# A change to a kernel

A Trainium2 kernel in raw Bass. Each change is traced through the code before it is run; then its result is given, and at the end why.

## The inputs

From the reference program:

~~~python
D_MODEL = 1024
BATCH = 1
SEQ = 256
DEPTH = 2
N_A = DEPTH // 2
N_B = DEPTH - N_A
CONV_W = 3
D_FF = 2816
N_HEADS = 16
N_KV_GROUPS = 4
HPG = N_HEADS // N_KV_GROUPS
HEAD_DIM = 64
CMP_LEN = 32
CMP_STRIDE = 16
CMP_HIDDEN = 128
SLC_LEN = 64
N_SEL = 16
WINDOW = 512
Q_BLOCK = 128
BAND = WINDOW + Q_BLOCK
N_BUCKETS = 32
MAX_DISTANCE = 128
N_KV_SLOTS = 6
EPS = 1e-6
NEG = -1e30
kernel_name = 'yoco_shortconv_nsa_hybrid'
_drawn_inputs = setup_inputs
def setup_inputs(seed: int = 0) -> dict:
    key = jax.random.key(seed)
    k = jax.random.split(key, 20)
    def nrm(kk, shape, scale):
        return jax.random.normal(kk, shape, jnp.float32) * scale
    def gain(kk, shape):
        return 1.0 + 0.02 * jax.random.normal(kk, shape, jnp.float32)
    d, f, hd = D_MODEL, D_FF, N_HEADS * HEAD_DIM
    return {
        'x': nrm(k[0], (BATCH, SEQ, d), 1.0),
        'mix_norm': gain(k[1], (DEPTH, d)),
        'a_w_in': nrm(k[2], (N_A, d, 3 * d), d ** -0.5),
        'a_conv': nrm(k[3], (N_A, CONV_W, d), CONV_W ** -0.5),
        'a_w_out': nrm(k[4], (N_A, d, d), d ** -0.5),
        'ffn_norm': gain(k[5], (DEPTH, d)),
        'ffn_up': nrm(k[6], (DEPTH, d, 2 * f), d ** -0.5),
        'ffn_conv': nrm(k[7], (DEPTH, CONV_W, 2 * f), CONV_W ** -0.5),
        'ffn_down': nrm(k[8], (DEPTH, f, d), f ** -0.5),
        'kv_norm': gain(k[9], (d,)),
        'w_kv': nrm(k[10], (d, N_KV_SLOTS * N_KV_GROUPS * HEAD_DIM), d ** -0.5),
        'cmp_pe': nrm(k[11], (2, CMP_LEN, HEAD_DIM), 0.1),
        'cmp_w1': nrm(k[12], (2, CMP_LEN * HEAD_DIM, CMP_HIDDEN), (CMP_LEN * HEAD_DIM) ** -0.5),
        'cmp_b1': nrm(k[13], (2, CMP_HIDDEN), 0.02),
        'cmp_w2': nrm(k[14], (2, CMP_HIDDEN, HEAD_DIM), CMP_HIDDEN ** -0.5),
        'b_w_qg': nrm(k[15], (N_B, d, hd + 3 * N_HEADS), d ** -0.5),
        'b_w_o': nrm(k[16], (N_B, hd, d), hd ** -0.5),
        'rel_bias': nrm(k[17], (N_BUCKETS, N_HEADS), 0.5),
        'final_norm': gain(k[18], (d,)),
    }
def setup_inputs(seed=0):
    import zlib
    import numpy as np
    out = dict(_drawn_inputs(seed))
    spreads = {}
    factors = {'ffn_norm': 3.358, 'kv_norm': 8.0, 'cmp_pe': 11.04, 'cmp_b1': 47.85, 'final_norm': 8.418}
    for name, (base, spread) in spreads.items():
        noise = np.random.default_rng([zlib.crc32(name.encode()), seed]).standard_normal(out[name].shape)
        drawn = base * np.exp(spread * noise) if base else spread * noise
        out[name] = jnp.asarray(drawn.astype(out[name].dtype))
    for name, factor in factors.items():
        out[name] = (out[name] * factor).astype(out[name].dtype)
    return out
~~~

## The kernel

This version passes the check below. Parts that the changes do not touch are left out, as marked.

~~~python
import math
from contextlib import ExitStack
import numpy as np
import concourse.bass as bass
from concourse import mybir
ALU = mybir.AluOpType
ACT = mybir.ActivationFunctionType
F32 = mybir.dt.float32
F32R = mybir.dt.float32r
P = 128
D = 1024
T = 256
KT = D // P
F = 2816
FU = F // P
AU = D // P
HEADS = 16
GROUPS = 4
HPG = HEADS // GROUPS
HD = 64
CL, CS = 32, 16
NC = (T - CL) // CS + 1
BUCKETS = 32
MAXD = 128
EPS = 1e-6
NEG = -1e30
PW = 1024
PAR = {}
# ... lines 29 to 33 left out
NPAR = _at
GAIN = {"mix0": 0, "ffn0": 1, "kv": 2, "mix1": 3, "ffn1": 4, "final": 5}
B_ORDER = ([("cmp", t) for t in range(4)] + [("key", t) for t in range(4)] + [("val", t) for t in range(4)]
           + [("w1", 0), ("gate", 0), ("w1", 1), ("q", 0), ("w1", 2), ("q", 1), ("w1", 3)] + [("q", t) for t in range(2, 8)]
           + [("o", t) for t in range(8)])
NB = len(B_ORDER)
UP_SLOTS, DOWN_SLOTS = 6, 3
AHEAD = 6
WARM = 18
O_FIRST = B_ORDER.index(("o", 0))
Q_BEFORE = 3
Q_ROUND = {0: 3, 2: 4, 4: 5, 6: 6, 8: 7}
Q_RING = 6
O_ROUND = {HEADS - 1: (0,), HEADS: (1,), HEADS + 1: (2, 3)}
def q_index(t):
    return B_ORDER.index(("q", t))
# ... lines 50 to 59 left out
        used, turns = {}, {}
# ... lines 61 to 70 left out
def bucket_of(dist):
    half = BUCKETS // 2
    if dist < half:
        return dist
    large = half + int(np.float32(np.log(np.float32(dist) / np.float32(half))) / np.float32(math.log(MAXD / half))
                       * np.float32(BUCKETS - half))
    return min(large, BUCKETS - 1)
def one_hot_of_distances():
    hot = np.zeros((BUCKETS + 1, 512), np.float32)
    for m in range(511):
        hot[bucket_of(255 - m) if m <= 255 else BUCKETS, m] = 1.0
    return hot
def build(nc, xT, par, hot, rel, a_up, a_down, f_up, f_down, b_up, b_down, scratch, out):
    piece = plan_pieces()
    ctx = ExitStack()
    with ctx:
        def sb(name, shape, dt=F32):
            return ctx.enter_context(nc.sbuf_tensor(name, shape, dt))
        def sem(name):
            return ctx.enter_context(nc.semaphore(name))
        x = sb("x", [P, KT, T])
        gx = sb("gx", [P, 2, KT * T], F32R)
        gx_hi, gx_lo = (gx[:, n, :].rearrange("p (k t) -> p k t", k=KT) for n in range(2))
# ... lines 94 to 98 left out
        bias = sb("bias", [P, HEADS, T])
        y = sb("y", [P, 2, 16 * 4 * NC], F32R)
        y_hi, y_lo = y[:, 0, :], y[:, 1, :]
        params = sb("params", [P, NPAR])
        rstd = sb("rstd", [P, T])
        sumsq = sb("sumsq", [P, 2, T])
        ones = sb("ones", [P, P])
        ident = sb("ident", [P, P])
        eps = sb("eps", [P, 1])
        vc = sb("vc", [2 * 32, 2, 2 * HD])
        WORK = 8736
        work = sb("work", [P, WORK])
        def part(at, n, rows=P):
            return work[0:rows, at:at + n]
# ... lines 113 to 116 left out
        squares_end = [part(3084 + 512 * b, 512) for b in range(4)]
# ... lines 118 to 125 left out
        HW = 3 * T
# ... lines 127 to 138 left out
        def span(e, n):
            if n < 2:
                return ends_soft[:, e // 2 % 2, n, e % 2, 0:(NC0, NC)[n]]
            at, w = SPANS[n]
            return soft[:, e % 4, at:at + w]
# ... lines 144 to 146 left out
        rstd_t = sb("rstd_t", [P, 4])
        tiny = sb("tiny", [P, 12])
        bank = [ctx.enter_context(nc.psum_tensor(f"bank{i}", [P, 512], F32)) for i in range(8)]
        landed = [sem(f"landed{s}") for s in range(UP_SLOTS + 1)]
        x_landed = [sem(f"x_landed{b}") for b in range(4)]
        par_landed, hot_landed, bias_landed = sem("par_landed"), sem("hot_landed"), sem("bias_landed")
        hi_up, lo_up, used_up = sem("hi_up"), sem("lo_up"), sem("used_up")
        hi_down, lo_down, used_down = sem("hi_down"), sem("lo_down"), sem("used_down")
        scaled, tapped, convolved, silued, y_done, y_hi_done, y_lo_done = (
            {s: sem(f"{n}_{s}") for s in ("a", "f0", "f1")}
            for n in ("scaled", "tapped", "convolved", "silued", "y_done", "y_hi_done", "y_lo_done"))
        acc_done, x_new = sem("acc_done"), sem("x_new")
        gx_hi_done, gx_lo_done = sem("gx_hi_done"), sem("gx_lo_done")
        gq_hi_done, gq_lo_done = sem("gq_hi_done"), sem("gq_lo_done")
        squared, summed, norm_summed = sem("squared"), sem("summed"), sem("norm_summed")
        deviated, rstd_done, padded = sem("deviated"), sem("rstd_done"), sem("padded")
# ... lines 163 to 169 left out
        cmp_mm, cmp_done = sem("cmp_mm"), sem("cmp_done")
        scored, biased, exped = sem("scored"), sem("biased"), sem("exped")
        recipd, weighted, normed, normed_far = sem("recipd"), sem("weighted"), sem("normed"), sem("normed_far")
        turned0, turned1, probs0, probs1 = sem("turned0"), sem("turned1"), sem("probs0"), sem("probs1")
        headed, o_hi_done, o_lo_done = sem("headed"), sem("o_hi_done"), sem("o_lo_done")
        zeroed = sem("zeroed")
        x_gained, x_far_gained = sem("x_gained"), sem("x_far_gained")
        out_done, out_far_done, stored = sem("out_done"), sem("out_far_done"), sem("stored")
        NORM = {"a": 0, "f0": 1, "b": 2, "f1": 3, "end": 4}
        GAIN_OF = {"a": "mix0", "f0": "ffn0", "b": "kv", "f1": "ffn1"}
        LAST_PIECE = {"f0": (used_down, piece[("a", "down", AU - 1, 0)]["n"]), "b": (used_down, piece[("f0", "down", FU - 1, 0)]["n"]),
                      "f1": (used_up, piece[("b", "up", NB - 1, 0)]["n"]), "end": (used_down, piece[("f1", "down", FU - 1, 0)]["n"])}
        RSTD_AT = {"a": 2, "f0": 3, "b": 5, "f1": 6, "end": 7}
        def looped(i):
            return not isinstance(i, int)
        ROUNDS = 6
        def gain(name, kt):
            at = PAR["gains"] + GAIN[name] * KT + kt
            return params[:, at:at + 1]
        def tap(st, c, i, k, ring, which):
            if st == "a":
                at = PAR["a_taps"] + 3 * k + which + 3 * ring * i
            else:
                at = PAR["f_taps"] + 3 * ((int(st[1]) * 2 + c) * FU + k) + which + 3 * ring * i
            return params[:, bass.ds(at, 1)]
        def gains_end(eng, queue, tiles, done):
            for kt in tiles:
                queue.wait_ge(squared, 4 * NORM["end"] + kt // 2 + 1)
                eng.tensor_scalar(x[:, kt, :], x[:, kt, :], gain("final", kt), None, ALU.mult).then_inc(done, 1)
        def piece_of(st, kind, k, c):
            return piece[(st, kind, k, c)]
        def before(q, st, kind):
            if st[0] == "f" and kind == "down":
                return max(-1 if q["prev"] is None else q["prev"], q["n"] - DOWN_SLOTS)
            return q["prev"]
        def stride(st, kind):
            return {"a": {"up": 6, "down": 2}}.get(st, {"up": 6, "down": 3})[kind]
        blocks = [y[:], gx[:, :, 0:16 * 4 * NC]]
        hidden = [bank[6], bank[3]]
        def pair_bank(b):
            return bank[b // 2 % 3][:, b % 2 * T:(b % 2 + 1) * T]
        ACC = {"a": 4, "f0": 4, "b": 0, "f1": 0}
        UP = {"a": 0, "f0": 0, "f1": 4}
        NORM_BANK = {"a": 3, "f0": 3, "b": 3, "f1": 7, "end": 7}
        ACC_BEFORE = {"f0": ACC["a"], "b": ACC["f0"], "f1": ACC["b"], "end": ACC["f1"]}
        def q_bank(t):
            return bank[{0: 1, 1: 0, 2: 2}.get(t, 7)][:, 0:T]
        block = ctx.enter_context(nc.Block())
        @block.sync
        def _(sp):
# ... lines 220 to 238 left out
            def ups(st, k, i=0):
                for c in range(3 if st == "a" else 2):
                    load(st, "up", k, c, i)
            def b_pieces(first, last):
                for b in range(first, last):
                    load("b", "up", b, 0)
            def x_tiles(b):
                sp.dma_start(x[:, 2 * b:2 * b + 2, :], xT[:, 2 * b:2 * b + 2, :]).then_inc(x_landed[b], 16)
# ... lines 247 to 264 left out
            ups("f0", 0)
            load("a", "down", AU - 2, 0)
            ups("f0", 1)
# ... lines 268 to 281 left out
                    b_pieces(4, 6)
                load(st, "down", FU - 1, 0)
                if st == "f0":
                    b_pieces(6, NB)
                    ups("f1", 0)
                    ups("f1", 1)
            for b in range(4):
                sp.wait_ge(*((out_done, b + 1) if b < 3 else (out_far_done, 1)))
                sp.dma_start(out[:, 2 * b:2 * b + 2, :], x[:, 2 * b:2 * b + 2, :]).then_inc(stored, 16)
            sp.wait_ge(stored, 64)
        @block.gpsimd
        def _(pool):
            nc.gpsimd.memset(ones[:], 1.0).then_inc(consts_done, 1)
            nc.gpsimd.memset(ident[:], 0.0).then_inc(consts_done, 1)
            nc.gpsimd.memset(eps[:], EPS).then_inc(consts_done, 1)
            nc.gpsimd.memset(rowmask[:], 1.0).then_inc(consts_done, 1)
            pool.wait_ge(consts_done, 4)
            nc.gpsimd.affine_select(out=ident[:], in_=ident[:], compare_op=ALU.not_equal, fill=1.0, base=0,
                                    pattern=[[-1, P]], channel_multiplier=1).then_inc(consts_done, 1)
            nc.gpsimd.affine_select(out=rowmask[:], in_=rowmask[:], compare_op=ALU.is_ge, fill=0.0, base=P - CL,
                                    pattern=[[0, 1]], channel_multiplier=-1).then_inc(consts_done, 1)
            nc.gpsimd.memset(vc[:], 0.0).then_inc(consts_done, 1)
            def norm(st):
                k = NORM[st]
                for b in range(1, 3):
                    pool.wait_ge(squared, 4 * k + b + 1)
                    if b > 1:
                        pool.wait_ge(summed, 2 * k + 1)
                    total = sumsq[:].rearrange("p h t -> p (h t)")
                    nc.gpsimd.tensor_tensor(total, total, squares[:, b % 2, :], ALU.add).then_inc(summed, 1)
            def pads(n):
                nc.gpsimd.memset(shifted[:, :, :, 0:2], 0.0).then_inc(padded, 1)
            def rest(st, kind, k, c):
                q = piece_of(st, kind, k, c)
                hi, lo = (hi_up, lo_up) if kind == "up" else (hi_down, lo_down)
                pool.wait_ge(hi, q["n"] + 1)
                pool.wait_ge(lo, q["n"])
                nc.gpsimd.tensor_tensor(w_lo[:, q["slot"], :], staged[:, min(q["slot"], UP_SLOTS), :],
                                        w_hi[:, q["slot"], :].bitcast(F32), ALU.subtract).then_inc(lo, 1)
# ... lines 321 to 333 left out
            for j in range(2):
# ... lines 335 to 343 left out
                nc.gpsimd.tensor_tensor(blocks[j][:, 1, :], block_in, blocks[j][:, 0, :].bitcast(F32),
                                        ALU.subtract).then_inc(block_lo_done, 1)
            pool.wait_ge(block_lo_done, 2)
            for r in range(2):
                nc.gpsimd.memset(ends_soft[:, r, 0, :, NC0:32], 0.0).then_inc(zeroed, 1)
                nc.gpsimd.memset(ends_soft[:, r, 1, :, NC:32], 0.0).then_inc(zeroed, 1)
            for e in range(HEADS):
                pool.wait_ge(weighted, e + 1)
                for n in NARROW:
                    q = nc.gpsimd.tensor_scalar(span(e, n), span(e, n), stats[:, e % 3, 12 + n:13 + n], None, ALU.mult)
                q.then_inc(normed, 1)
            pool.wait_ge(headed, HEADS // 2)
            pads(1)
            rest("f1", "up", 1, 1)
            norm("f1")
            rest("f1", "down", FU - 1, 0)
            gains_end(nc.gpsimd, pool, range(KT - 2, KT), x_far_gained)
            pool.wait_ge(x_far_gained, 2)
            pool.wait_ge(rstd_done, RSTD_AT["end"])
            nc.gpsimd.tensor_tensor(x[:, 6:8, :], x[:, 6:8, :], rstd[:].unsqueeze(1).to_broadcast([P, 2, T]),
                                    ALU.mult).then_inc(out_far_done, 1)
        @block.scalar
        def _(act):
            preloads = []
            def preload(func):
                n = len(preloads)
                preloads.append(func)
                nc.scalar.activation(tiny[:, n:n + 1], eps[:], func)
            act.wait_ge(consts_done, 3)
            preload(ACT.Copy)
            def lead(st, kind, k, c, i=0):
                q = piece_of(st, kind, k, c)
                move = stride(st, kind) * i
                s = min(q["slot"], UP_SLOTS)
                hi, used = (hi_up, used_up) if kind == "up" else (hi_down, used_down)
                if kind == "up":
                    act.wait_ge(landed[s], 16 * q["turn"] + 16 * i)
                else:
                    act.wait_ge(landed[s], 16 * (q["n"] + 1) + 16 * move)
                last = before(q, st, kind)
                if last is not None and last >= 0:
                    act.wait_ge(used, last + 1 + move)
                n = 8 * 3 * HEADS if st == "b" and B_ORDER[k][0] == "gate" else PW
                nc.scalar.activation(w_hi[:, q["slot"], 0:n], staged[:, s, 0:n], ACT.Copy).then_inc(hi, 1)
            def norm(st, between=(), meanwhile=()):
                k = NORM[st]
                def leads(b):
                    for kt in (2 * b, 2 * b + 1):
                        nc.scalar.activation(gx_hi[:, kt, :], x[:, kt, :], ACT.Copy,
                                             scale=gain(GAIN_OF[st], kt)).then_inc(gx_hi_done, 1)
                if st == "a":
                    act.wait_ge(par_landed, 16)
                    for b in range(4):
                        act.wait_ge(x_landed[b], 16)
                        leads(b)
                        if b == 1:
                            lead("a", "up", 0, 0)
                    for q in between:
                        lead(*q)
                if st == "end":
                    preload(ACT.Sqrt)
                for b in range(4):
                    if st != "a":
                        act.wait_ge(x_new, 4 * (k - 1) + b + 1)
                    if st not in ("a", "end"):
                        leads(b)
                    if st == "end":
                        dst = squares_end[b]
                    elif b == 0:
                        dst = sumsq[:].rearrange("p h t -> p (h t)")
                    else:
                        if b == 3:
                            act.wait_ge(summed, 2 * k + 1)
                        dst = squares[:, b % 2, :]
                    nc.scalar.activation(dst, x[:, 2 * b:2 * b + 2, :].rearrange("p k t -> p (k t)"),
                                         ACT.Square).then_inc(squared, 1)
                if st != "end":
                    preload(ACT.Sqrt)
                for q in meanwhile:
                    lead(*q)
                act.wait_ge(norm_summed, k + 1)
                q = nc.scalar.activation(deviation, bank[NORM_BANK[st]][:, 0:T], ACT.Sqrt, bias=eps[:], scale=1.0 / D)
                if st == "b":
                    q = nc.scalar.activation(rstd_t[:, 2:4], bank[NORM_BANK[st]][:, T:T + 2], ACT.Sqrt, bias=eps[:], scale=1.0 / D)
                q.then_inc(deviated, 1)
                if st[0] == "f":
                    preload(ACT.Silu)
            def step(st, k, ahead, i=0):
                ring = 2 if st == "a" else 3
                r = k % ring
                u = k + ring * i
                early, middle, late = ahead
                for q in early:
                    lead(*q)
                for c in range(1 if st == "a" else 2):
                    if c == 0:
                        act.wait_ge(scaled[st], u + 1)
                    nc.scalar.activation(conv[:, r, c, :], shifted[:, r, c, 2:2 + T], ACT.Copy,
                                         scale=tap(st, c, i, k, ring, 2)).then_inc(tapped[st], 1)
                for q in middle:
                    lead(*q)
                if st != "a":
                    act.wait_ge(convolved[st], 4 * u + 3)
                    nc.scalar.activation(conv[:, r, 0, :], conv[:, r, 0, :], ACT.Silu).then_inc(silued[st], 1)
                act.wait_ge(y_done[st], u + 1)
                q = piece_of(st, "down", k, 0)
                back = {"a": 2, "f0": 3, "f1": 3}[st]
                if k >= back or looped(i):
                    act.wait_ge(used_down, q["n"] - back + 1 + stride(st, "down") * i)
                nc.scalar.activation(y_hi[:, r * T:(r + 1) * T], conv[:, r, 1, :], ACT.Copy).then_inc(y_hi_done[st], 1)
                for q in late:
                    lead(*q)
            def stage(st, nxt):
                if st == "a":
                    step(st, 0, AHEAD_A(0))
                    step(st, 1, AHEAD_A(1))
                    with act.Fori(0, 2) as i:
                        for k in (2, 3):
                            step(st, k, AHEAD_A(k, i), i)
                    step(st, AU - 2, ([("a", "down", AU - 2, 0)] + nxt[0:1], nxt[1:2], nxt[2:3] + [("a", "down", AU - 1, 0)]))
                    step(st, AU - 1, ([], [], nxt[3:]))
                else:
                    step(st, 0, ([], [], [(st, "down", 1, 0)]))
                    with act.Fori(0, ROUNDS) as i:
                        for k in (1, 2, 3):
                            step(st, k, AHEAD_F(st, k, i), i)
                    early, middle, late = AHEAD_F(st, FU - 3)
                    step(st, FU - 3, (early, middle, late + nxt[0:1]))
                    step(st, FU - 2, (nxt[1:2], nxt[2:3], [(st, "down", FU - 1, 0)]))
                    step(st, FU - 1, ([], [], nxt[3:]))
# ... lines 474 to 480 left out
            UB = piece[("b", "up", 0, 0)]["n"]
# ... lines 482 to 506 left out
            for e in range(HEADS + 4):
# ... lines 508 to 520 left out
                if 2 <= e < HEADS + 2:
                    h = e - 2
                    act.wait_ge(turned0, h + 1)
                    if h >= 2:
                        act.wait_ge(headed, h // 2)
                    nc.scalar.activation(probsT[:, h % 2, 0:512], bank[4][:], ACT.Copy).then_inc(probs0, 1)
                if e in Q_ROUND:
                    lead("b", "up", q_index(Q_ROUND[e]) + AHEAD, 0)
            for q in WHILE_O:
                lead(*q)
            norm("f1", meanwhile=SOON("f1"))
            stage("f1", [])
            norm("end")
        @block.vector
        def _(dve):
            def rest(st, kind, k, c, i=0):
                q = piece_of(st, kind, k, c)
                move = stride(st, kind) * i
                s = min(q["slot"], UP_SLOTS)
                hi, lo = (hi_up, lo_up) if kind == "up" else (hi_down, lo_down)
                dve.wait_ge(hi, q["n"] + 1 + move)
                if (st, kind, k, c) in AFTER_POOL and not looped(i):
                    dve.wait_ge(lo, q["n"])
                n = 8 * 3 * HEADS if st == "b" and B_ORDER[k][0] == "gate" else PW
                nc.vector.tensor_tensor(w_lo[:, q["slot"], 0:n], staged[:, s, 0:n], w_hi[:, q["slot"], 0:n].bitcast(F32),
                                        ALU.subtract).then_inc(lo, 1)
            def norm(st, between=(), meanwhile=()):
                k = NORM[st]
                def residual(b):
                    if b < 3:
                        dve.wait_ge(acc_done, 3 * (k - 1) + b + 1)
                    else:
                        done, n = LAST_PIECE[st]
                        dve.wait_ge(done, n + 1)
                    xb = x[:, 2 * b:2 * b + 2, :].rearrange("p k t -> p (k t)")
                    nc.vector.tensor_tensor(xb, xb, bank[ACC_BEFORE[st] + b][:], ALU.add).then_inc(x_new, 1)
                if st != "a":
                    residual(0)
                    residual(1)
                for b in range(4):
                    if st != "end":
                        for kt in (2 * b, 2 * b + 1):
                            dve.wait_ge(gx_hi_done, 8 * k + kt + 1)
                            if st == "a":
                                dve.wait_ge(par_landed, 16)
                                dve.wait_ge(x_landed[b], 16)
                            nc.vector.scalar_tensor_tensor(gx_lo[:, kt, :], x[:, kt, :], gain(GAIN_OF[st], kt),
                                                           gx_hi[:, kt, :].bitcast(F32), ALU.mult, ALU.subtract).then_inc(gx_lo_done, 1)
                    if st == "a" and b == 1:
                        rest("a", "up", 0, 0)
                    if st != "a" and b < 2:
                        residual(b + 2)
                if st == "end":
                    gains_end(nc.vector, dve, range(KT - 2), x_gained)
                for q in (*between, *meanwhile):
                    rest(*q)
                dve.wait_ge(deviated, k + 1)
                nc.vector.reciprocal(rstd[:], deviation).then_inc(rstd_done, 1)
                if st == "a":
                    dve.wait_ge(rstd_done, 1)
                    nc.vector.tensor_tensor(rstd2, rstd[:], rstd[:], ALU.mult).then_inc(rstd_done, 1)
                elif st == "b":
                    nc.vector.reciprocal(rstd_t[:, 0:2], rstd_t[:, 2:4]).then_inc(rstd_done, 1)
                dve.wait_ge(rstd_done, RSTD_AT[st])
            def step(st, k, ahead, i=0):
                ring = 2 if st == "a" else 3
                r = k % ring
                u = k + ring * i
                early, middle, late = ahead
                last = piece_of(st, "up", k, 2 if st == "a" else 1)
                dve.wait_ge(used_up, last["n"] + 1 + stride(st, "up") * i)
                if st == "a":
                    nc.vector.tensor_tensor(shifted[:, r, 1, 2:2 + T], bank[2 * r][:, 0:T], rstd[:], ALU.mult)
                    nc.vector.tensor_tensor(conv[:, r, 1, :], bank[2 * r][:, T:2 * T], rstd2, ALU.mult).then_inc(convolved[st], 1)
                    dve.wait_ge(convolved[st], 3 * u + 1)
                    nc.vector.tensor_tensor(shifted[:, r, 0, 2:2 + T], bank[2 * r + 1][:, 0:T], conv[:, r, 1, :],
                                            ALU.mult).then_inc(scaled[st], 1)
                    halves, per, off = 1, 3, 1
                else:
                    nc.vector.tensor_tensor(shifted[:, r, :, 2:2 + T], bank[UP[st] + r][:].rearrange("p (c t) -> p c t", c=2),
                                            rstd[:].unsqueeze(1).to_broadcast([P, 2, T]), ALU.mult).then_inc(scaled[st], 1)
                    halves, per, off = 2, 4, 0
                for q in early:
                    rest(*q)
                for c in range(halves):
                    dve.wait_ge(tapped[st], halves * u + c + 1)
                    nc.vector.scalar_tensor_tensor(conv[:, r, c, :], shifted[:, r, c, 1:1 + T], tap(st, c, i, k, ring, 1),
                                                   conv[:, r, c, :], ALU.mult, ALU.add).then_inc(convolved[st], 1)
                for c in range(halves):
                    dve.wait_ge(convolved[st], per * u + off + c + 1)
                    nc.vector.scalar_tensor_tensor(conv[:, r, c, :], shifted[:, r, c, 0:T], tap(st, c, i, k, ring, 0),
                                                   conv[:, r, c, :], ALU.mult, ALU.add).then_inc(convolved[st], 1)
                for q in middle:
                    rest(*q)
                dve.wait_ge(convolved[st], per * u + per)
                if st == "a":
                    nc.vector.tensor_tensor(conv[:, r, 1, :], conv[:, r, 0, :], shifted[:, r, 1, 2:2 + T],
                                            ALU.mult).then_inc(y_done[st], 1)
                else:
                    dve.wait_ge(silued[st], u + 1)
                    nc.vector.tensor_tensor(conv[:, r, 1, :], conv[:, r, 0, :], conv[:, r, 1, :],
                                            ALU.mult).then_inc(y_done[st], 1)
                dve.wait_ge(y_hi_done[st], u + 1)
                nc.vector.tensor_tensor(y_lo[:, r * T:(r + 1) * T], conv[:, r, 1, :], y_hi[:, r * T:(r + 1) * T].bitcast(F32),
                                        ALU.subtract).then_inc(y_lo_done[st], 1)
                for q in late:
                    rest(*q)
            def stage(st, nxt):
                if st == "a":
                    step(st, 0, AHEAD_A(0))
                    step(st, 1, AHEAD_A(1))
                    with dve.Fori(0, 2) as i:
                        for k in (2, 3):
                            step(st, k, AHEAD_A(k, i), i)
                    step(st, AU - 2, ([("a", "down", AU - 2, 0)] + nxt[0:1], nxt[1:2], nxt[2:3]))
                    step(st, AU - 1, NOTHING)
                else:
                    step(st, 0, ([], [], [(st, "down", 1, 0)]))
                    with dve.Fori(0, ROUNDS) as i:
                        for k in (1, 2, 3):
                            step(st, k, AHEAD_F(st, k, i), i)
                    early, middle, late = AHEAD_F(st, FU - 3)
                    step(st, FU - 3, (early, middle, late + nxt[0:1]))
                    step(st, FU - 2, (nxt[1:2], nxt[2:3], []))
                    step(st, FU - 1, NOTHING)
# ... lines 646 to 654 left out
            UB = piece[("b", "up", 0, 0)]["n"]
            def query(t):
                dve.wait_ge(used_up, UB + q_index(t) + 1)
                nc.vector.scalar_tensor_tensor(backwards(qT[:, t % Q_RING, :]), q_bank(t).rearrange("p (k t) -> p k t", k=2), HD ** -0.5,
                                               rstd[:].rearrange("p (k t) -> p k t", k=2), ALU.mult, ALU.mult).then_inc(b_evacuated, 1)
# ... lines 660 to 777 left out
                    q.then_inc(probs1, 1)
            for q in WHILE_O[:-1]:
                rest(*q)
            norm("f1", meanwhile=SOON("f1"))
            dve.wait_ge(padded, 2)
            stage("f1", [])
            norm("end")
            dve.wait_ge(x_gained, KT - 2)
            for b in range(3):
                nc.vector.tensor_tensor(x[:, 2 * b:2 * b + 2, :], x[:, 2 * b:2 * b + 2, :],
                                        rstd[:].unsqueeze(1).to_broadcast([P, 2, T]), ALU.mult).then_inc(out_done, 1)
        @block.tensor
        def _(pe):
            def three(out_ap, whi, wlo, xhi, xlo, start, stop):
                nc.tensor.matmul(out_ap, whi, xhi, start=start, stop=False, skip_group_check=True)
                nc.tensor.matmul(out_ap, whi, xlo, start=False, stop=False, skip_group_check=True)
                return nc.tensor.matmul(out_ap, wlo, xhi, start=False, stop=stop, skip_group_check=True)
            def product(q, dst, xh, xl, first, move=0, fresh=None, hi_sem=None):
                s = q["slot"]
                pe.wait_ge(lo_up, q["n"] + 1 + move)
                for kt in range(KT):
                    if fresh is not None:
                        pe.wait_ge(fresh, hi_sem + kt + 1)
                    mm = three(dst, w_hi[:, s, kt * P:kt * P + P], w_lo[:, s, kt * P:kt * P + P],
                               xh[:, kt, :], xl[:, kt, :], first and kt == 0, kt == KT - 1)
                mm.then_inc(used_up, 1)
            def up_place(st, k, c):
                if st == "a":
                    b, half = 2 * (k % 2) + c // 2, c % 2
                else:
                    b, half = UP[st] + k % 3, c
                return bank[b][:, half * T:(half + 1) * T], half == 0
            def up(st, k, i=0):
                fresh = (gx_lo_done, 8 * NORM[st]) if k == 0 else (None, None)
                ring = 2 if st == "a" else 3
                if k >= ring:
                    pe.wait_ge(scaled[st], k - ring + 1 + ring * i)
                move = stride(st, "up") * i
                for c in range(3 if st == "a" else 2):
                    dst, first = up_place(st, k, c)
                    product(piece_of(st, "up", k, c), dst, gx_hi, gx_lo, first, move, *fresh)
            def together(st, todo):
                for q, dst, first in todo:
                    pe.wait_ge(lo_up, q["n"] + 1)
                for kt in range(KT):
                    pe.wait_ge(gx_lo_done, 8 * NORM[st] + kt + 1)
                    if kt == KT - 1:
                        norm(st)
                    for q, dst, first in todo:
                        s = q["slot"]
                        mm = three(dst, w_hi[:, s, kt * P:kt * P + P], w_lo[:, s, kt * P:kt * P + P], gx_hi[:, kt, :],
                                   gx_lo[:, kt, :], first and kt == 0, kt == KT - 1)
                        if kt == KT - 1:
                            mm.then_inc(used_up, 1)
            def share(acc, first, last, s, yh, yl):
                for m in range(KT):
                    mm = three(bank[acc + m // 2][:, (m % 2) * T:(m % 2 + 1) * T], w_hi[:, s, m * P:m * P + P],
                               w_lo[:, s, m * P:m * P + P], yh, yl, first and m % 2 == 0, last)
                    if last and m in (1, 3, 5):
                        mm.then_inc(acc_done, 1)
                return mm
            def down(st, k, i=0):
                ring = 2 if st == "a" else 3
                r = k % ring
                q = piece_of(st, "down", k, 0)
                pe.wait_ge(y_lo_done[st], k + 1 + ring * i)
                pe.wait_ge(lo_down, q["n"] + 1 + stride(st, "down") * i)
                first = not looped(i) and k == 0
                last = not looped(i) and k == (AU if st == "a" else FU) - 1
                share(ACC[st], first, last, q["slot"], y_hi[:, r * T:(r + 1) * T], y_lo[:, r * T:(r + 1) * T]).then_inc(used_down, 1)
            def norm(st):
                k = NORM[st]
                if st == "end":
                    for b in range(4):
                        pe.wait_ge(squared, 4 * k + b + 1)
                        for h in range(2):
                            mm = nc.tensor.matmul(bank[NORM_BANK[st]][:, 0:T], ones[:], squares_end[b][:, h * T:h * T + T],
                                                  start=(b, h) == (0, 0), stop=(b, h) == (3, 1), skip_group_check=True)
                    mm.then_inc(norm_summed, 1)
                    return
                pe.wait_ge(summed, 2 * k + 2)
                pe.wait_ge(squared, 4 * k + 4)
                if k == 0:
                    pe.wait_ge(consts_done, 6)
                parts = [sumsq[:, 0, :], sumsq[:, 1, :], squares[:, 1, 0:T], squares[:, 1, T:2 * T]]
                for h, sq in enumerate(parts):
                    mm = nc.tensor.matmul(bank[NORM_BANK[st]][:, 0:T], ones[:], sq, start=h == 0, stop=h == 3, skip_group_check=True)
                if st == "b":
                    for t in range(2):
                        for h, sq in enumerate(parts):
                            mm = nc.tensor.matmul(bank[NORM_BANK[st]][:, T + t:T + t + 1], sq[:, t * P:t * P + P], ones[:, 0:1],
                                                  start=False, stop=h == 3, skip_group_check=True)
                mm.then_inc(norm_summed, 1)
            def stage(st):
                if st == "a":
                    up(st, 0)
                    norm(st)
                    pe.wait_ge(hot_landed, 32)
                    pe.wait_ge(table_done, 1)
                    nc.tensor.matmul(bank[4][0:HEADS, 0:384], table_sb, hot_sb[:, 0:384], start=True, stop=True).then_inc(rows_done, 1)
                    pe.wait_ge(deviated, 1)
                    up(st, 1)
                    for k in (2, 3):
                        up(st, k)
                        down(st, k - 2)
                    with pe.Fori(1, AU // 2 - 1) as i:
                        for k in (2, 3):
                            up(st, k, i)
                            down(st, k - 2, i)
                    down(st, AU - 2)
                    down(st, AU - 1)
                else:
                    together(st, [(piece_of(st, "up", k, c), *up_place(st, k, c)) for k in range(2) for c in range(2)])
                    up(st, 2)
                    down(st, 0)
                    with pe.Fori(0, ROUNDS) as i:
                        for k in (3, 4, 5):
                            up(st, k, i)
                            down(st, k - 2, i)
                    up(st, FU - 1)
                    for k in range(FU - 3, FU):
                        down(st, k)
            pe.wait_ge(consts_done, 1)
            for n in range(WARM):
                nc.tensor.matmul(bank[5][:, 0:P], ones[:], ones[:], start=True, stop=True)
            stage("a")
            stage("f0")
            UB = piece[("b", "up", 0, 0)]["n"]
            def queries(t):
                if t == 3:
                    pe.wait_ge(gate_done, 1)
                elif t > 3:
                    pe.wait_ge(b_evacuated, 8 + t)
                product(piece_of("b", "up", q_index(t), 0), q_bank(t), gq_hi, gq_lo, True)
            def compressed():
                pe.wait_ge(hidden_done, 1)
                hid = gelu[:, 4, :]
                w2 = params[:, PAR["w2"]:PAR["w2"] + 2 * HD]
                nc.tensor.matmul(bank[6][0:HD, 128:188], w2[:, 0:HD], hid[:, 0:60], start=True, stop=True)
                for g in range(GROUPS):
                    at = 32 * (g % 2)
                    mm = nc.tensor.matmul(bank[6][at:at + NC, 256 + HD * g:256 + HD * g + HD], hid[:, 60 + NC * g:60 + NC * g + NC],
                                          w2[:, HD:2 * HD], start=True, stop=True)
                mm.then_inc(cmp_mm, 1)
# ... lines 922 to 1026 left out
            def project(i):
                if i == 0:
                    pe.wait_ge(biased, HEADS)
                pe.wait_ge(o_lo_done, i + 1)
                q = piece_of("b", "up", O_FIRST + i, 0)
                pe.wait_ge(lo_up, q["n"] + 1)
                share(ACC["b"], i == 0, i == 7, q["slot"], gx_hi[:, i, :], gx_lo[:, i, :]).then_inc(used_up, 1)
# ... lines 1034 to 1044 left out
                    scores((e + 1) // 2)
                for i in O_ROUND.get(e, ()):
                    project(i)
            for i in range(sum(map(len, O_ROUND.values())), 8):
                project(i)
            stage("f1")
            norm("end")
SPANS = [None, None, (0, P), (P, T), (P + T, P), (2 * P + T, T)]
NARROW, WIDE = (0, 1, 2, 4), (3, 5)
def head_of(e):
    i, p = e // 2, e % 2
    return (2 * (i // HPG) + p) * HPG + i % HPG
def backwards(ap):
    return ap.rearrange("p (k t) -> p k t", k=2)[:, :, ::-1]
NOTHING = ([], [], [])
AFTER_POOL = {("f0", "down", 0, 0), ("f0", "up", 2, 0), ("b", "up", 4, 0), ("f1", "down", 0, 0), ("f1", "up", 2, 0)}
def UPS(st, k, i=0):
    return [(st, "up", k, c, i) for c in range(3 if st == "a" else 2)]
def B_PIECES(a, b):
    return [("b", "up", k, 0) for k in range(a, b)]
def AHEAD_A(k, i=0):
    up = UPS("a", k + 2, i)
    return up[:1], up[1:], [("a", "down", k, 0, i)]
def AHEAD_F(st, k, i=0):
    up = UPS(st, k + 2, i)
    return up[:1], up[1:], [(st, "down", k + 1, 0, i)]
def SOON(st):
    return [(st, "down", 0, 0)] + UPS(st, 2)
WHILE_O = B_PIECES(NB - 2, NB) + UPS("f1", 0) + UPS("f1", 1)
def kernel(x, mix_norm, a_w_in, a_conv, a_w_out, ffn_norm, ffn_up, ffn_conv, ffn_down, kv_norm, w_kv, cmp_pe,
# ... lines 1075 to 1078 left out
    tiles = lambda w, n: c(np.asarray(w).reshape(KT, P, n, P).transpose(2, 1, 0, 3)).reshape(n, P, PW)
# ... lines 1080 to 1109 left out
    args = [nc.dram_tensor(f"in_{k}", v.shape, F32, kind="ExternalInput").ap() for k, v in arrays.items()]
    scratch = nc.dram_tensor("bias_rows", [HEADS, 384], F32, kind="Internal").ap()
    out = nc.dram_tensor("out", (P, KT, T), F32, kind="ExternalOutput").ap()
# ... lines 1113 to 1116 left out
~~~

## The check

Each version is built for the chip and then run in the instruction-level simulator with its race detector on. The run must end, and the outputs must be finite and agree with the reference within bounds. A version can fail by a data race, a semaphore race, a deadlock, NaN or inf, wrong values, a read of memory that it has not written, or a refusal by the build. The simulator fills memory that was never written with NaN and refuses most reads of bytes that still belong to an earlier tile.

## Change 1, to the kernel above

~~~diff
--- before.py
+++ after.py
@@ -173,7 +173,7 @@
         turned0, turned1, probs0, probs1 = sem("turned0"), sem("turned1"), sem("probs0"), sem("probs1")
         headed, o_hi_done, o_lo_done = sem("headed"), sem("o_hi_done"), sem("o_lo_done")
         zeroed = sem("zeroed")
-        x_gained, x_far_gained = sem("x_gained"), sem("x_far_gained")
+        x_gained, rstd_copied = sem("x_gained"), sem("rstd_copied")
         out_done, out_far_done, stored = sem("out_done"), sem("out_far_done"), sem("stored")
         NORM = {"a": 0, "f0": 1, "b": 2, "f1": 3, "end": 4}
         GAIN_OF = {"a": "mix0", "f0": "ffn0", "b": "kv", "f1": "ffn1"}
@@ -192,10 +192,6 @@
             else:
                 at = PAR["f_taps"] + 3 * ((int(st[1]) * 2 + c) * FU + k) + which + 3 * ring * i
             return params[:, bass.ds(at, 1)]
-        def gains_end(eng, queue, tiles, done):
-            for kt in tiles:
-                queue.wait_ge(squared, 4 * NORM["end"] + kt // 2 + 1)
-                eng.tensor_scalar(x[:, kt, :], x[:, kt, :], gain("final", kt), None, ALU.mult).then_inc(done, 1)
         def piece_of(st, kind, k, c):
             return piece[(st, kind, k, c)]
         def before(q, st, kind):
@@ -285,8 +281,11 @@
                     b_pieces(6, NB)
                     ups("f1", 0)
                     ups("f1", 1)
-            for b in range(4):
-                sp.wait_ge(*((out_done, b + 1) if b < 3 else (out_far_done, 1)))
+            for n, b in enumerate((1, 2, 0, 3)):
+                if b:
+                    sp.wait_ge(out_done, b)
+                else:
+                    sp.wait_ge(out_far_done, 1)
                 sp.dma_start(out[:, 2 * b:2 * b + 2, :], x[:, 2 * b:2 * b + 2, :]).then_inc(stored, 16)
             sp.wait_ge(stored, 64)
         @block.gpsimd
@@ -357,10 +356,11 @@
             rest("f1", "up", 1, 1)
             norm("f1")
             rest("f1", "down", FU - 1, 0)
-            gains_end(nc.gpsimd, pool, range(KT - 2, KT), x_far_gained)
-            pool.wait_ge(x_far_gained, 2)
-            pool.wait_ge(rstd_done, RSTD_AT["end"])
-            nc.gpsimd.tensor_tensor(x[:, 6:8, :], x[:, 6:8, :], rstd[:].unsqueeze(1).to_broadcast([P, 2, T]),
+            pool.wait_ge(squared, 4 * NORM["end"] + 2)
+            nc.gpsimd.tensor_tensor(squares_end[0], squares_end[0], squares_end[1], ALU.add).then_inc(summed, 1)
+            pool.wait_ge(x_gained, KT)
+            pool.wait_ge(rstd_copied, 1)
+            nc.gpsimd.tensor_tensor(x[:, 0:2, :], x[:, 0:2, :], rstd[:].unsqueeze(1).to_broadcast([P, 2, T]),
                                     ALU.mult).then_inc(out_far_done, 1)
         @block.scalar
         def _(act):
@@ -400,16 +400,12 @@
                             lead("a", "up", 0, 0)
                     for q in between:
                         lead(*q)
-                if st == "end":
-                    preload(ACT.Sqrt)
                 for b in range(4):
                     if st != "a":
                         act.wait_ge(x_new, 4 * (k - 1) + b + 1)
-                    if st not in ("a", "end"):
+                    if st != "a":
                         leads(b)
-                    if st == "end":
-                        dst = squares_end[b]
-                    elif b == 0:
+                    if b == 0:
                         dst = sumsq[:].rearrange("p h t -> p (h t)")
                     else:
                         if b == 3:
@@ -417,8 +413,7 @@
                         dst = squares[:, b % 2, :]
                     nc.scalar.activation(dst, x[:, 2 * b:2 * b + 2, :].rearrange("p k t -> p (k t)"),
                                          ACT.Square).then_inc(squared, 1)
-                if st != "end":
-                    preload(ACT.Sqrt)
+                preload(ACT.Sqrt)
                 for q in meanwhile:
                     lead(*q)
                 act.wait_ge(norm_summed, k + 1)
@@ -428,6 +423,17 @@
                 q.then_inc(deviated, 1)
                 if st[0] == "f":
                     preload(ACT.Silu)
+            def norm_end():
+                k = NORM["end"]
+                for b in range(3):
+                    act.wait_ge(x_new, 4 * (k - 1) + b + 1)
+                    nc.scalar.activation(squares_end[b], x[:, 2 * b:2 * b + 2, :].rearrange("p k t -> p (k t)"),
+                                         ACT.Square).then_inc(squared, 1)
+                for h in range(2):
+                    act.wait_ge(x_new, 4 * (k - 1) + 4 + h)
+                    nc.scalar.activation(squares_end[3][:, h * T:h * T + T], x[:, 6 + h, :], ACT.Square).then_inc(squared, 1)
+                act.wait_ge(rstd_done, RSTD_AT["end"])
+                nc.scalar.activation(rstd[:], bank[4][:, 0:T], ACT.Copy).then_inc(rstd_copied, 1)
             def step(st, k, ahead, i=0):
                 ring = 2 if st == "a" else 3
                 r = k % ring
@@ -530,7 +536,7 @@
                 lead(*q)
             norm("f1", meanwhile=SOON("f1"))
             stage("f1", [])
-            norm("end")
+            norm_end()
         @block.vector
         def _(dve):
             def rest(st, kind, k, c, i=0):
@@ -558,20 +564,17 @@
                     residual(0)
                     residual(1)
                 for b in range(4):
-                    if st != "end":
-                        for kt in (2 * b, 2 * b + 1):
-                            dve.wait_ge(gx_hi_done, 8 * k + kt + 1)
-                            if st == "a":
-                                dve.wait_ge(par_landed, 16)
-                                dve.wait_ge(x_landed[b], 16)
-                            nc.vector.scalar_tensor_tensor(gx_lo[:, kt, :], x[:, kt, :], gain(GAIN_OF[st], kt),
-                                                           gx_hi[:, kt, :].bitcast(F32), ALU.mult, ALU.subtract).then_inc(gx_lo_done, 1)
+                    for kt in (2 * b, 2 * b + 1):
+                        dve.wait_ge(gx_hi_done, 8 * k + kt + 1)
+                        if st == "a":
+                            dve.wait_ge(par_landed, 16)
+                            dve.wait_ge(x_landed[b], 16)
+                        nc.vector.scalar_tensor_tensor(gx_lo[:, kt, :], x[:, kt, :], gain(GAIN_OF[st], kt),
+                                                       gx_hi[:, kt, :].bitcast(F32), ALU.mult, ALU.subtract).then_inc(gx_lo_done, 1)
                     if st == "a" and b == 1:
                         rest("a", "up", 0, 0)
                     if st != "a" and b < 2:
                         residual(b + 2)
-                if st == "end":
-                    gains_end(nc.vector, dve, range(KT - 2), x_gained)
                 for q in (*between, *meanwhile):
                     rest(*q)
                 dve.wait_ge(deviated, k + 1)
@@ -582,6 +585,29 @@
                 elif st == "b":
                     nc.vector.reciprocal(rstd_t[:, 0:2], rstd_t[:, 2:4]).then_inc(rstd_done, 1)
                 dve.wait_ge(rstd_done, RSTD_AT[st])
+            def norm_end():
+                k = NORM["end"]
+                for b in range(3):
+                    dve.wait_ge(acc_done, 3 * (k - 1) + b + 1)
+                    xb = x[:, 2 * b:2 * b + 2, :].rearrange("p k t -> p (k t)")
+                    nc.vector.tensor_tensor(xb, xb, bank[ACC_BEFORE["end"] + b][:], ALU.add).then_inc(x_new, 1)
+                done, n = LAST_PIECE["end"]
+                dve.wait_ge(done, n + 1)
+                for h in range(2):
+                    nc.vector.tensor_tensor(x[:, 6 + h, :], x[:, 6 + h, :], bank[ACC_BEFORE["end"] + 3][:, h * T:h * T + T],
+                                            ALU.add).then_inc(x_new, 1)
+                for kt in range(KT):
+                    dve.wait_ge(squared, 4 * k + min(kt // 2, 3) + 1 + (kt == 7))
+                    nc.vector.tensor_scalar(x[:, kt, :], x[:, kt, :], gain("final", kt), None, ALU.mult).then_inc(x_gained, 1)
+                dve.wait_ge(norm_summed, k + 1)
+                nc.vector.tensor_scalar(bank[4][:, 0:T], bank[NORM_BANK["end"]][:, 0:T], 1.0 / D, None, ALU.mult).then_inc(deviated, 1)
+                dve.wait_ge(deviated, k + 1)
+                nc.vector.tensor_scalar(bank[4][:, 0:T], bank[4][:, 0:T], EPS, -0.5, ALU.add, ALU.mult).then_inc(rstd_done, 1)
+                dve.wait_ge(rstd_done, RSTD_AT["end"])
+                dve.wait_ge(x_gained, KT)
+                for b in range(1, 4):
+                    nc.vector.tensor_tensor(x[:, 2 * b:2 * b + 2, :], x[:, 2 * b:2 * b + 2, :],
+                                            bank[4][:, 0:T].unsqueeze(1).to_broadcast([P, 2, T]), ALU.mult).then_inc(out_done, 1)
             def step(st, k, ahead, i=0):
                 ring = 2 if st == "a" else 3
                 r = k % ring
@@ -781,11 +807,7 @@
             norm("f1", meanwhile=SOON("f1"))
             dve.wait_ge(padded, 2)
             stage("f1", [])
-            norm("end")
-            dve.wait_ge(x_gained, KT - 2)
-            for b in range(3):
-                nc.vector.tensor_tensor(x[:, 2 * b:2 * b + 2, :], x[:, 2 * b:2 * b + 2, :],
-                                        rstd[:].unsqueeze(1).to_broadcast([P, 2, T]), ALU.mult).then_inc(out_done, 1)
+            norm_end()
         @block.tensor
         def _(pe):
             def three(out_ap, whi, wlo, xhi, xlo, start, stop):
@@ -829,8 +851,8 @@
                                    gx_lo[:, kt, :], first and kt == 0, kt == KT - 1)
                         if kt == KT - 1:
                             mm.then_inc(used_up, 1)
-            def share(acc, first, last, s, yh, yl):
-                for m in range(KT):
+            def share(acc, first, last, s, yh, yl, tiles=range(KT)):
+                for m in tiles:
                     mm = three(bank[acc + m // 2][:, (m % 2) * T:(m % 2 + 1) * T], w_hi[:, s, m * P:m * P + P],
                                w_lo[:, s, m * P:m * P + P], yh, yl, first and m % 2 == 0, last)
                     if last and m in (1, 3, 5):
@@ -845,16 +867,33 @@
                 first = not looped(i) and k == 0
                 last = not looped(i) and k == (AU if st == "a" else FU) - 1
                 share(ACC[st], first, last, q["slot"], y_hi[:, r * T:(r + 1) * T], y_lo[:, r * T:(r + 1) * T]).then_inc(used_down, 1)
+            def last_downs():
+                turns = [(FU - 2, range(0, 5)), (FU - 1, range(0, 2)), (FU - 1, range(2, 4)), (FU - 2, range(5, 6)),
+                         (FU - 1, range(4, 6)), (FU - 2, range(6, 8)), (FU - 1, range(6, 8))]
+                for k, tiles in turns:
+                    r = k % 3
+                    q = piece_of("f1", "down", k, 0)
+                    if tiles[0] == 0:
+                        pe.wait_ge(y_lo_done["f1"], k + 1)
+                        pe.wait_ge(lo_down, q["n"] + 1)
+                    mm = share(ACC["f1"], False, k == FU - 1, q["slot"], y_hi[:, r * T:(r + 1) * T], y_lo[:, r * T:(r + 1) * T], tiles)
+                    if tiles[-1] == 7:
+                        mm.then_inc(used_down, 1)
+            def norm_end():
+                k = NORM["end"]
+                total = bank[NORM_BANK["end"]][:, 0:T]
+                pe.wait_ge(squared, 4 * k + 3)
+                for h in range(2):
+                    nc.tensor.matmul(total, ones[:], squares_end[2][:, h * T:h * T + T], start=h == 0, stop=False, skip_group_check=True)
+                pe.wait_ge(summed, 9)
+                for h in range(2):
+                    nc.tensor.matmul(total, ones[:], squares_end[0][:, h * T:h * T + T], start=False, stop=False, skip_group_check=True)
+                for h in range(2):
+                    pe.wait_ge(squared, 4 * k + 4 + h)
+                    mm = nc.tensor.matmul(total, ones[:], squares_end[3][:, h * T:h * T + T], start=False, stop=h == 1, skip_group_check=True)
+                mm.then_inc(norm_summed, 1)
             def norm(st):
                 k = NORM[st]
-                if st == "end":
-                    for b in range(4):
-                        pe.wait_ge(squared, 4 * k + b + 1)
-                        for h in range(2):
-                            mm = nc.tensor.matmul(bank[NORM_BANK[st]][:, 0:T], ones[:], squares_end[b][:, h * T:h * T + T],
-                                                  start=(b, h) == (0, 0), stop=(b, h) == (3, 1), skip_group_check=True)
-                    mm.then_inc(norm_summed, 1)
-                    return
                 pe.wait_ge(summed, 2 * k + 2)
                 pe.wait_ge(squared, 4 * k + 4)
                 if k == 0:
@@ -895,8 +934,12 @@
                             up(st, k, i)
                             down(st, k - 2, i)
                     up(st, FU - 1)
-                    for k in range(FU - 3, FU):
-                        down(st, k)
+                    down(st, FU - 3)
+                    if st == "f0":
+                        down(st, FU - 2)
+                        down(st, FU - 1)
+                    else:
+                        last_downs()
             pe.wait_ge(consts_done, 1)
             for n in range(WARM):
                 nc.tensor.matmul(bank[5][:, 0:P], ones[:], ones[:], start=True, stop=True)
@@ -1048,7 +1091,7 @@
             for i in range(sum(map(len, O_ROUND.values())), 8):
                 project(i)
             stage("f1")
-            norm("end")
+            norm_end()
 SPANS = [None, None, (0, P), (P, T), (P + T, P), (2 * P + T, T)]
 NARROW, WIDE = (0, 1, 2, 4), (3, 5)
 def head_of(e):
~~~

### Trace

**Step 1. Hunks.**
- Semaphores: `x_far_gained` goes, `rstd_copied` arrives; `gains_end` is deleted.
- SP: output blocks are stored in order 1, 2, 0, 3, on `out_done` or `out_far_done`.
- Pool: adds `squares_end[0] += squares_end[1]` (increments `summed`); its final multiply moves from `x[:, 6:8]` to `x[:, 0:2]`.
- ACT: `norm` loses its end branches; new `norm_end` squares four blocks, the last in halves, then copies `bank[4]` to `rstd`.
- DVE: `norm` loses its end branches; new `norm_end` does residuals, eight gains, the reciprocal root in `bank[4]`, and three multiplies.
- PE: `share` takes `tiles`; new `last_downs` and `norm_end`; stage f1 calls `last_downs`.

**Step 2. `last_downs`: is each accumulation complete when announced?** FU = 22, so FU-2 = 20 and FU-1 = 21.
- The turns are: 20 on tiles 0-4; 21 on 0,1; 21 on 2,3; 20 on 5; 21 on 4,5; 20 on 6,7; 21 on 6,7.
- Every tile receives both pieces once. `acc_done` fires for k = 21 at m = 1, 3, 5, each after both pieces of its bank, giving 10, 11, 12.
- DVE waits `3 * (k - 1) + b + 1` = 10, 11, 12 with k = 4.
- `first` is False throughout, so no start flag clears bits. Moving tiles of the same sums is only reordering.
- `used_down` rises for piece 20, then piece 21, as before.

Both input waits (`y_lo_done`, `lo_down`) fire on the turns with `tiles[0] == 0`, which are the first turns of 20 and of 21.

**Step 3. Could waiting for y of 21 before finishing 20 deadlock?** ACT's step 21 needs `used_down >= q["n"] - 3 + 1`, which is met when piece 18 is done. Its weight lead uses `max(prev, n - DOWN_SLOTS)`, where n-3 is again piece 18. The value of `prev` comes from `plan_pieces`, partly left out. Since `before` combines it with n-3 for the three-slot down ring, the printed lines show no need for piece 20. No cycle appears.

**Step 4. Residual counts and banks.** `x_new` stands at 12 after f0, b and f1. DVE adds three blocks (13, 14, 15) and two halves (16, 17). ACT waits 13, 14, 15, then `12 + 4 + h` = 16, 17.
- Blocks 0-2 read banks 0-2 after their last matmul. PE's next writes are in later banks.
- Bank 3 is read after `used_down` reaches `n + 1`, when all tiles are done.

These accesses are ordered.

**Step 5. `squared` and the gains.** Four earlier norms give 16; `norm_end` gives 17, 18, 19, 20, 21. Pool waits 18, covering blocks 0 and 1. PE waits 19 for block 2, then 20 and 21 for the halves.
- DVE's gain wait is 17, 17, 18, 18, 19, 19, 20 for kt 0-6, and for kt 7 `16 + 3 + 1 + 1` = 21.
- So each in-place gain follows ACT's square of that tile.

The removed `gains_end` waits have a counterpart here.

**Step 6. Pool's sum.** `summed` is 8 after four norms of two increments, then 9; PE waits 9 before reading `squares_end[0]`. `squares_end[1]` is read only by Pool. The four blocks start at 3084 + 512b and are disjoint. What else occupies those columns is partly left out. The printed timing is that ACT's first write follows `x_new` 13, after PE has consumed y of 21 and so after the vector steps ended. Pool touches only SBUF, which is legal.

**Step 7. Bank 7 matmuls.** The first uses `start=h == 0`, which clears the bits of the bank; the other five accumulate, and the last stops. The six products cover block 2, blocks 0+1 and block 3, so the total is the full sum of squares. `norm_summed` becomes 5, and DVE waits `k + 1` = 5. The old reader of bank 7, ACT's f1 deviation, precedes ACT's new squares and is reported through `deviated`, which DVE waited on.

**Step 8. Is `bank[4]` free?** Stage f1's up places are banks 4 + k % 3, and k = 21 lands in bank 4. DVE's step 21 reads it after `used_up`, and the y chain of that step finishes before `acc_done`. DVE then writes fp32 from one PSUM input, legal on both counts. The in-place second instruction waits `deviated` 5, so its read is ordered. The tail multiply has one PSUM input and one SBUF input, also legal.

**Step 9. What do the two instructions compute?** First: `bank[4] = bank[7] * (1/D)`, the mean square m. Second: `tensor_scalar(bank[4], bank[4], EPS, -0.5, ALU.add, ALU.mult)`.
- In the operand order of `(scalar1, scalar2, op0, op1)`, this yields (m + EPS) times -0.5.
- The removed path took Sqrt of (sum/D + eps) and then `reciprocal`, which is (m + EPS) to the power -0.5.
- For m = 4 the old factor is 0.5 and the new one is -2. For m = 1 they are 1 and -0.5.

The sign alone is wrong for every positive m. Does a later instruction repair it? The next users are `nc.scalar.activation(rstd[:], bank[4][:, 0:T], ACT.Copy)` and the three DVE multiplies, all using the value as it stands. Nothing takes a root or reciprocal. All of `out` becomes finite and of opposite sign.

**Step 10. Tail order.** `rstd_done` goes 6 to 7, and ACT, DVE and Pool chains hang on it. ACT's write of `rstd` follows DVE's last read in step 21 through that semaphore. Pool waits `rstd_copied` 1 and `x_gained` 8 before `x[:, 0:2]`; DVE waits `x_gained` 8 before blocks 1-3. Stores wait `out_done` 1 and 2, `out_far_done` 1, `out_done` 3, matching blocks 1, 2, 0, 3. No missing increment is found.

**Step 11. Is bank 4 shared by two engines?** After `rstd_done` 7, ACT copies bank 4 while DVE may read it for block 1. The Trainium skill's PSUM page says even two reads of one bank × quadrant by different engines can collide on the chip. The values have no write between them, so no ordinary data race exists. Whether the check's detector counts two reads is not stated; their overlap depends on timing, since `x_gained` is usually already full.

**Step 12. Weighing.** Semaphore counts, accumulation and buffer order close in steps 2 to 8 and 10. The read overlap on bank 4 is possible but uncertain as a reported fault. The arithmetic of step 9 is wrong on every schedule: the output carries -0.5(m + EPS) in place of the inverse root. The forecast is a run that ends with finite values far from the reference. The change is a complete reworking of the tail with one wrong operation, not plainly a stub.

Verdict before the run: it gives wrong values (chance of passing: 3 in 100).

### Result

The version failed with a data race.

~~~text
PsumBankConflict: PSUM bank conflict (core 0): DVE READ(bank4) and the earlier Activation READ(bank4) both use PSUM bank 4, partitions 0-31, and nothing orders them: the earlier instruction is Activation instruction #591 and engine DVE is only synchronized with Activation instructions through #590.
Prior Instruction I-1628 : ACT Activation wait:S[rstd_done]>=7 out=[dt.float32@rstd_set:[[256, 128], [1, 256]]] in=[dt.float32@bank4_set:[[512, 128], [1, 256]], 0, 1, 0] func=ActivationFunctionType.Copy  update:S[rstd_copied]++1
Current Instruction I-3044 : DVE TensorTensor wait:S[x_gained]>=8 out=[dt.float32@x_set+512:[[2048, 128], [1, 512]]] in=[dt.float32@x_set+512:[[2048, 128], [1, 512]], dt.float32@bank4_set:[[512, 128], [0, 2], [1, 256]]] op=AluOpType.mult  update:S[out_done]++1
~~~

## Trying a fix

Step 11 found it: Activation I-1628 and DVE I-3044 both read bank 4, both released by `rstd_done` 7, neither waiting for the other. DVE needs `rstd_copied` 1 before its multiplies. Step 9's separate fault also needs mending: its second operation must be a power.

~~~diff
--- before.py
+++ after.py
@@ -603,7 +603,8 @@
                 nc.vector.tensor_scalar(bank[4][:, 0:T], bank[NORM_BANK["end"]][:, 0:T], 1.0 / D, None, ALU.mult).then_inc(deviated, 1)
                 dve.wait_ge(deviated, k + 1)
-                nc.vector.tensor_scalar(bank[4][:, 0:T], bank[4][:, 0:T], EPS, -0.5, ALU.add, ALU.mult).then_inc(rstd_done, 1)
+                nc.vector.tensor_scalar(bank[4][:, 0:T], bank[4][:, 0:T], EPS, -0.5, ALU.add, ALU.pow).then_inc(rstd_done, 1)
                 dve.wait_ge(rstd_done, RSTD_AT["end"])
                 dve.wait_ge(x_gained, KT)
+                dve.wait_ge(rstd_copied, 1)
                 for b in range(1, 4):
                     nc.vector.tensor_tensor(x[:, 2 * b:2 * b + 2, :], x[:, 2 * b:2 * b + 2, :],
~~~

ACT's copy needs only `rstd_done` 7, which DVE raises before the new wait, so no cycle arises; `rstd_copied` rises once. All three DVE multiplies then follow the copy's bank 4 read, while Pool reads `rstd` in SBUF. The power gives the inverse root that both users multiply by. The remaining risk is that the power operation is refused or unsupported here, since no printed line uses it. Chance of passing: 88 in 100.

The patched version was refused by the build.

~~~text
DOES NOT COMPILE: (TensorScalarPtr: I-3041)Source Kernel "kernel:"File "kernel.py",line 605 [INTERNAL_ERROR] [NCC_IXCG864] ISA check failed
 6# 0x00005604F798659B in bin/walrus_driver
[cut]
~~~

### A second try, on top of the first

The build stops before the simulator, so nothing contradicts the bank 4 ordering, but the arithmetic half fell short. The refused instruction, `TensorScalarPtr` I-3041 at line 605, is the patched `tensor_scalar` with `EPS, -0.5`: line 605 counts to it from the hunk that begins at 585. NCC_IXCG864 is an ISA check; the rest is cut. Its only change was the second operation, so the likely reason is that this instruction does not take a power there. The inverse root must come from operations the kernel already builds: ACT's `Sqrt` of bank 7 with `bias=eps[:]` and `scale=1.0 / D` into `deviation`, then DVE's `reciprocal`. Writing that into bank 4 keeps the reworked tail, its copy into `rstd` and the `rstd_copied` wait.

~~~diff
--- before.py
+++ after.py
@@ -426,4 +426,5 @@
             def norm_end():
                 k = NORM["end"]
+                preload(ACT.Sqrt)
                 for b in range(3):
                     act.wait_ge(x_new, 4 * (k - 1) + b + 1)
@@ -433,4 +434,6 @@
                     act.wait_ge(x_new, 4 * (k - 1) + 4 + h)
                     nc.scalar.activation(squares_end[3][:, h * T:h * T + T], x[:, 6 + h, :], ACT.Square).then_inc(squared, 1)
+                act.wait_ge(norm_summed, k + 1)
+                nc.scalar.activation(deviation, bank[NORM_BANK["end"]][:, 0:T], ACT.Sqrt, bias=eps[:], scale=1.0 / D).then_inc(deviated, 1)
                 act.wait_ge(rstd_done, RSTD_AT["end"])
                 nc.scalar.activation(rstd[:], bank[4][:, 0:T], ACT.Copy).then_inc(rstd_copied, 1)
@@ -600,8 +603,6 @@
                     dve.wait_ge(squared, 4 * k + min(kt // 2, 3) + 1 + (kt == 7))
                     nc.vector.tensor_scalar(x[:, kt, :], x[:, kt, :], gain("final", kt), None, ALU.mult).then_inc(x_gained, 1)
-                dve.wait_ge(norm_summed, k + 1)
-                nc.vector.tensor_scalar(bank[4][:, 0:T], bank[NORM_BANK["end"]][:, 0:T], 1.0 / D, None, ALU.mult).then_inc(deviated, 1)
                 dve.wait_ge(deviated, k + 1)
-                nc.vector.tensor_scalar(bank[4][:, 0:T], bank[4][:, 0:T], EPS, -0.5, ALU.add, ALU.pow).then_inc(rstd_done, 1)
+                nc.vector.reciprocal(bank[4][:, 0:T], deviation).then_inc(rstd_done, 1)
                 dve.wait_ge(rstd_done, RSTD_AT["end"])
                 dve.wait_ge(x_gained, KT)
~~~

`norm_summed` 5 releases ACT's root, `deviated` 5 releases DVE's reciprocal, `rstd_done` 7 releases ACT's copy and `rstd_copied` 1 releases both multipliers: one chain, no cycle. Bank 7 then has one reader, and bank 4's two readers are ordered. The original kernel used the same root, `deviation` and one preload here, so `tiny` holds no more columns. The risks are the reciprocal's PSUM output and a further hidden conflict in the tail. Chance of passing: 85 in 100.

The patched version passed the check.

The pass confirms the order between the two reads of bank 4 and, through ACT's `Sqrt` and DVE's `reciprocal`, values within bounds; it was not run on a chip. The fault is cured. DVE's multiplies give up their overlap with ACT's copy, and the root returns to ACT, a part of the change undone. No run shows why the power was refused, nor tests the restored preload alone. Where `deviation` is placed stands in left-out lines; that writing it there conflicts with none of the tail's other accesses rests on the original kernel's use and on this pass.

## Why change 1 failed

The deciding rule is on the Trainium skill's PSUM page: two engines on one bank and quadrant must be ordered, reads against reads included. A run on a chip could go wrong where the two reads overlap: that page measured ScalarE-read with VectorE-read raising `PSUM_COLLISION`, with wrong data for colliding readers. The original kernel had both DVE and Pool read `rstd` in SBUF, so no bank was shared.

Step 9's fault has a rule of its own: a multiply by -0.5 is not a power of -0.5.

The trace in hindsight. Step 11 found the exact pair and the rule, then let it go: "Whether the check's detector counts two reads is not stated; their overlap depends on timing". The check judges order, not timing, and the result shows that it counts two unordered reads of one PSUM bank as a conflict.

Step 12 called the overlap "possible but uncertain" and ranked step 9 above it. Step 9's finding follows from the printed `ALU.add, ALU.mult`, but no run shows its wrong values: the conflict stopped the first run before outputs were compared, and the patched version no longer has that line. Step 12's forecast of a run that ends with finite values was false: the run stopped at the conflict.

Step 6's "after PE has consumed y of 21" is too strong, though it does not decide the case: at `acc_done` 10 PE has used that y on tiles 0 and 1 only. The vector steps have ended by then all the same.

To carry over. When a change puts two engines on one PSUM bank, look for an order between their accesses, by a direct wait or through other waits. Two accesses by different engines to one bank and quadrant, two reads included, need that order, or else separate banks or quadrants. Here the race was met before wrong outputs were compared.
